# A change to a kernel

A Trainium2 kernel in raw Bass. Each change is traced through the code before it is run; then its result is given, and at the end why.

## The inputs

From the reference program:

~~~python
D_MODEL = 1024
BATCH = 1
SEQ = 2048
DEPTH = 1
D_MIX = D_MODEL
ATTN_WIDTH = D_MIX // 2
SSM_WIDTH = D_MIX - ATTN_WIDTH
QK_NOPE_DIM = 128
QK_ROPE_DIM = 64
V_HEAD_DIM = 128
N_ATTN_HEADS = ATTN_WIDTH // V_HEAD_DIM
Q_RANK = D_MODEL // 4
KV_RANK = D_MODEL // 8
ROPE_THETA = 10000.0
Q_BLOCK = 128
SSM_GROUP_CH = 16
SSM_GROUPS = SSM_WIDTH // SSM_GROUP_CH
SSM_STATE = 64
DT_MIN = 1e-3
DT_MAX = 1e-1
EPS = 1e-6
SPLITS = (Q_RANK, KV_RANK, QK_ROPE_DIM, ATTN_WIDTH, SSM_WIDTH, SSM_WIDTH)
D_IN = sum(SPLITS)
CTX_LEN = 256
GRID_W = 64
HEAD_DIM = 64
ATTN_HEADS = 8
ATTN_KV_HEADS = 2
GQA_GROUP = ATTN_HEADS // ATTN_KV_HEADS
RET_HEADS = 4
RET_QK_DIM = 64
RET_V_DIM = 128
ATTN_WIDTH_2 = ATTN_HEADS * HEAD_DIM
RET_WIDTH = RET_HEADS * RET_V_DIM
MIX_WIDTH = ATTN_WIDTH_2 + RET_WIDTH
PROJ_SIZES = (ATTN_WIDTH_2, ATTN_KV_HEADS * HEAD_DIM, ATTN_KV_HEADS * HEAD_DIM,
              RET_HEADS * RET_QK_DIM, RET_HEADS * RET_QK_DIM, RET_WIDTH, RET_WIDTH)
N_GROUPS = 4
def setup_inputs(seed=0):
    out = dict(first_inputs(seed))
    for name, value in second_inputs(seed + 1).items():
        if name != "x":
            out[name + "_2"] = value
    return out
def setup_inputs(seed=0):
    import zlib
    import numpy as np
    out = dict(_drawn_inputs(seed))
    spreads = {}
    factors = {'s5_lam_re': 64.0,
     'b_glu': 8.0,
     'ctx_2': 4.735,
     'c_ctx_2': 4.066,
     'b_ada_2': 6.044,
     'norm1_g_2': 5.173,
     'attn_q_norm_2': 8.0,
     'attn_k_norm_2': 8.0,
     'ret_gn_g_2': 8.0,
     'ret_gn_b_2': 8.0,
     'norm2_g_2': 4.031,
     'moe_b_grp_2': 8.0,
     'moe_b_exp_2': 27.973}
    for name, (base, spread) in spreads.items():
        noise = np.random.default_rng([zlib.crc32(name.encode()), seed]).standard_normal(out[name].shape)
        drawn = base * np.exp(spread * noise) if base else spread * noise
        out[name] = jnp.asarray(drawn.astype(out[name].dtype))
    for name, factor in factors.items():
        out[name] = (out[name] * factor).astype(out[name].dtype)
    return out
~~~

## The kernel

This version passes the check below. Parts that the changes do not touch are left out, as marked.

~~~python
import math
from contextlib import ExitStack
import numpy as np
import concourse.bass as bass
from concourse import mybir
F32 = mybir.dt.float32
I32 = mybir.dt.int32
F32R = mybir.dt.float32r
ALU = mybir.AluOpType
ACT = mybir.ActivationFunctionType
AX_X = mybir.AxisListType.X
ds = bass.ds
P = 128
# ... lines 14 to 17 left out
NT = SEQ // P
EPS = 1e-6
QR, KVR, RD = 256, 128, 64
# ... lines 21 to 27 left out
NCH = SEQ // T8
NG, GC, NS = 32, 16, 64
# ... lines 30 to 34 left out
def bcast(ap, shape):
    return ap.to_broadcast(shape)
# ... lines 37 to 76 left out
        for sem in self.cleared:
            self.nc.release_semaphore(sem)
        self.spent.extend(self.sems)
    def sb(self, name, shape, dt=F32):
        return self.ctx.enter_context(self.nc.sbuf_tensor(f"{self.stage}_{name}", shape, dt))
    def ps(self, name, shape=(P, BANK), dt=F32):
        return self.ctx.enter_context(self.nc.psum_tensor(f"{self.stage}_{name}", list(shape), dt))
    def sem(self, name):
        self.sems.append(self.nc.alloc_semaphore(f"{self.stage}_{name}"))
        return self.sems[-1]
def in_turn(eng, sem):
    n = [0]
    def do(ins):
        n[0] += 1
        ins.then_inc(sem, 1)
        eng.wait_ge(sem, n[0])
# ... lines 93 to 103 left out
GB = 8
DG = 2 * GB
HG = GB // 2
NDG = 2 * NG
POWERS = T8 + 1
TABLES = ("Bb", "Cf", "Bf", "Cb")
def project_1(nc, I, D, C):
    with ExitStack() as ctx:
# ... lines 112 to 150 left out
        S = {n: k.sem(n) for n in names}
        x_loaded, stored_1, stored_2 = ([k.sem(f"{n}{b}") for b in range(2)] for n in ("x_loaded", "stored_1_", "stored_2_"))
        w_cols = [(0, ZC)] + [(ZC + n * AW, ZC + (n + 1) * AW) for n in range(3)]
        w_loaded = [k.sem(f"w_loaded{n}") for n in range(4)]
# ... lines 155 to 411 left out
        def _(dve):
# ... lines 413 to 415 left out
            def rotate(i, src, dst, heads):
                shape = [P, heads, half]
# ... lines 418 to 433 left out
            def rope_angles():
                shape = [P, NT, RD // 2]
# ... lines 436 to 442 left out
            def power_angles():
                shape = [P, NDG, POWERS]
# ... lines 445 to 476 left out
            def bases():
                shape = [P, NDG, GC]
# ... lines 479 to 493 left out
            def table(c):
                q, what = c // 4, TABLES[c % 4]
                shape = [P, GB, POWERS, GC]
# ... lines 497 to 514 left out
            def angles(m):
                shape = [P, HG, NCH]
# ... lines 517 to 607 left out
def attention(nc, I, C, M, stage, copied, heads, dv, key_tiles, scale, nope, key_sets, sets_of_head, value_parts, parts_of_head, load_query,
              query_dmas, values, out):
    with ExitStack() as ctx:
# ... lines 611 to 643 left out
        S = {n: k.sem(n) for n in names}
# ... lines 645 to 647 left out
        stored = [k.sem(f"stored{b}") for b in range(2)]
# ... lines 649 to 706 left out
        def _(pool):
# ... lines 708 to 725 left out
            def modulation(t):
# ... lines 727 to 732 left out
                shape = [P, 2, KC, P]
# ... lines 734 to 954 left out
def s5(nc, I, D, C, M):
    TURNS = NG // HG
    HD2 = 2 * HG
    with ExitStack() as ctx:
# ... lines 959 to 974 left out
        S = {n: k.sem(n) for n in names}
# ... lines 976 to 1167 left out
        def _(dve):
# ... lines 1169 to 1189 left out
            shape = [GC, NG, GC]
# ... lines 1191 to 1198 left out
def mix_1(nc, I, D, C, M):
    with ExitStack() as ctx:
# ... lines 1201 to 1225 left out
        S = {n: k.sem(n) for n in names}
        loaded, x_loaded, stored, y_loaded = ([k.sem(f"{n}{b}") for b in range(2)] for n in ("loaded", "x_loaded", "stored", "y_loaded"))
# ... lines 1228 to 1329 left out
                dve.scalar_tensor_tensor(flat(tha), flat(tha), 1.0, GA[b][:], ALU.add, ALU.mult).then_inc(S["step"], 1)
# ... lines 1331 to 1340 left out
                dve.tensor_tensor(a[:], a[:], thg[:], ALU.mult).then_inc(S["step"], 1)
# ... lines 1342 to 1381 left out
        def _(act):
# ... lines 1383 to 1390 left out
            def tile(t):
# ... lines 1392 to 1408 left out
                act.activation(sd_a[:], ss_a[:], ACT.Sqrt, bias=eps4[:], scale=4 / AW).then_inc(S["std_ready"], 1)
# ... lines 1410 to 1419 left out
                act.activation(CH[b][:, 0:SM, :].rearrange("p a b -> p (a b)"), pTr[:], ACT.Copy).then_inc(S["ca_ready"], 1)
                act.wait_ge(S["cs_ready"], i + 1)
                act.activation(CH[b][:, SM:KC, :], CS[:], ACT.Copy).then_inc(S["cs_high"], 1)
# ... lines 1423 to 1426 left out
            def weights_high(chunks):
                for c in chunks:
                    act.activation(WH[:, c, :], low_part(c).bitcast(F32), ACT.Copy, scale=out_g[:, c:c + 1]).then_inc(S["w_high"], 1)
# ... lines 1430 to 1488 left out
HR, RV = 4, 128
CTX = 256
NC2 = CTX // P
RW = HR * RV
QA, KA, RQ = HA * HD, HKV * HD, HR * HD
PROJ = QA + 2 * KA + 2 * RQ + 2 * RW
BANKS2 = ((0, 512), (512, 1024), (1024, 1280), (1280, 1792), (1792, 2304))
EARLY = 1
def project_2(nc, I, D, C, M):
    with ExitStack() as ctx:
# ... lines 1499 to 1506 left out
        Z = k.sb("Z", [P, NH + 2 * HR, HD])
        ZR = k.sb("ZR", [P, NH + 2 * HR, HD])
        t1, t2 = k.sb("t1", [P, NH + 2 * HR, HD // 2]), k.sb("t2", [P, NH + 2 * HR, HD // 2])
# ... lines 1510 to 1520 left out
        names = """weights_loaded turn ssq_done std_ready rstd_ready h_ready hT_ps hT_ready z_ps zq_moved zk_moved zr_moved v_moved g_moved
            hss_done hsd_ready hr_ready zn_ready roped tr_ps tr_moved sq_ready rope_1 kr_moved w_high w_split hT_full hT_low v_stored t_stored""".split()
        S = {n: k.sem(n) for n in names}
        x_loaded = [M["x_first_loaded"], k.sem("x_loaded1")]
        w_loaded = M["w_in_2_loaded"] + [k.sem(f"w_loaded{n}") for n in range(EARLY, len(BANKS2))]
# ... lines 1526 to 1547 left out
        def _(sp):
# ... lines 1549 to 1558 left out
            for n in range(EARLY, len(BANKS2)):
                lo, hi = BANKS2[n]
                sp.dma_start(low_part(n).bitcast(F32), w_view[:, :, lo:hi]).then_inc(w_loaded[n], 16)
            def store(t):
# ... lines 1563 to 1567 left out
                sp.dma_start(D["vr"].rearrange("(h p) x -> p h x", p=P)[:, :, ds(t.i * RV, RV)], VR[:].rearrange("p (h d) -> p h d", d=RV)).then_inc(S["v_stored"], 16)
                sp.dma_start(D["gr"].rearrange("(h p) x -> p h x", p=P)[:, :, ds(t.i * RV, RV)], GR[:].rearrange("p (h d) -> p h d", d=RV)).then_inc(S["v_stored"], 16)
# ... lines 1570 to 1636 left out
        def _(act):
            def square_sum(t):
# ... lines 1639 to 1644 left out
                act.activation(std[b][:], ssq[b][:], ACT.Sqrt, bias=C["eps"][:], scale=1 / DM).then_inc(S["std_ready"], 1)
            def modulate(t):
# ... lines 1647 to 1655 left out
                act.activation(HH[b][:], HF[:], ACT.Copy).then_inc(S["hT_ready"], 1)
            def tile(t):
# ... lines 1658 to 1665 left out
                act.activation(VR[:], pZ[3][:], ACT.Copy).then_inc(S["v_moved"], 1)
# ... lines 1667 to 1669 left out
                act.activation(GR[:], pZ[4][:], ACT.Copy).then_inc(S["g_moved"], 1)
# ... lines 1671 to 1673 left out
            def moves(t):
                for n in range(3):
# ... lines 1676 to 1680 left out
                    act.activation(dst.rearrange("p a b -> p (a b)"), (pR, pT[0], pT[1])[n][:, 0:width], ACT.Copy).then_inc(S["tr_moved"], 1)
            act.sem_inc(S["tr_moved"], 1)
            def weights_high(n):
                lo, hi = BANKS2[n]
                act.wait_ge(w_loaded[n], 16)
                act.activation(WH[:, :, lo:hi], low_part(n).bitcast(F32), ACT.Copy).then_inc(S["w_high"], 1)
# ... lines 1687 to 1696 left out
        def _(dve):
            half = HD // 2
            def normalise(t):
                i, b = t.i, t.b
                dve.wait_ge(S["std_ready"], i + 1)
# ... lines 1702 to 1708 left out
            def tile(t):
# ... lines 1710 to 1722 left out
                dve.tensor_copy(Z[:, NH:NH + HR, :].rearrange("p h d -> p (h d)"), pZ[1][:, 2 * KA:BANK]).then_inc(S["zk_moved"], 1)
                dve.wait_ge(S["z_ps"], 5 * i + 3)
                dve.tensor_copy(Z[:, NH + HR:NH + 2 * HR, :].rearrange("p h d -> p (h d)"), pZ[2][:, 0:RQ]).then_inc(S["zr_moved"], 1)
                if not is_last(t):
                    low(after(t))
            def norm_rope(t):
# ... lines 1729 to 1739 left out
                dve.tensor_tensor(Z[:, 0:NH, :], Z[:, 0:NH, :], bcast(hr[:].unsqueeze(2), [P, NH, HD]), ALU.mult).then_inc(S["zn_ready"], 1)
                dve.wait_ge(S["zn_ready"], 2 * i + 1)
                dve.tensor_tensor(Z[:, 0:HA, :], Z[:, 0:HA, :], bcast(gq[:].unsqueeze(1), [P, HA, HD]), ALU.mult)
                dve.tensor_tensor(Z[:, HA:NH, :], Z[:, HA:NH, :], bcast(gk[:].unsqueeze(1), [P, HKV, HD]), ALU.mult).then_inc(S["zn_ready"], 1)
                dve.wait_ge(S["zn_ready"], 2 * i + 2)
                all_h = NH + 2 * HR
# ... lines 1746 to 1749 left out
                else:
                    shape = [P, all_h, half]
                    c = bcast(cos[:, ds(i, 1), :], shape)
                    s = bcast(sin[:, ds(i, 1), :], shape)
# ... lines 1754 to 1762 left out
                dve.tensor_scalar(KR[:], ZR[:, NH + HR:all_h, :].rearrange("p h d -> p (h d)"), 1.0, None, ALU.mult).then_inc(S["kr_moved"], 1)
# ... lines 1764 to 1775 left out
def attention_2(nc, C, D):
# ... lines 1777 to 1786 left out
    scale = HD ** -0.5
    with ExitStack() as ctx:
# ... lines 1789 to 1807 left out
        names = """v_loaded v_ones k_zeros k_rows k_split k_high q_zeros q_high_act q_high q_split max_ps maxed top_ready row_ps row_ready
            v_high v_low p_high p_low s_ps p_ready o_ps rec_ready o_ready zeros_ready yb_zeroed""".split()
        S = {n: k.sem(n) for n in names}
        k_loaded = [k.sem(f"k_loaded{g}") for g in range(HKV)]
        q_loaded = [k.sem(f"q_loaded{b}") for b in range(2)]
        stored = [k.sem(f"stored{b}") for b in range(2)]
        block = ctx.enter_context(nc.Block())
        @block.sync
        def _(sp):
# ... lines 1817 to 1832 left out
            for i in range(NT):
# ... lines 1834 to 1837 left out
                sp.dma_start(D["ao2"].rearrange("(h p) t -> p h t", p=HD)[:, :, i * P:(i + 1) * P], OT[i % 2][:]).then_inc(stored[i % 2], 16)
            for b in range(2):
                sp.wait_ge(stored[b], 16 * (NT // 2))
            sp.wait_ge(S["yb_zeroed"], 16 * (NB - SURE))
        @block.gpsimd
        def _(pool):
# ... lines 1844 to 1846 left out
            for g in range(HKV):
                pool.memset(KL[g][0:HD, :].bitcast(F32), 0.0).then_inc(S["k_zeros"], 1)
            pool.wait_ge(S["k_zeros"], HKV)
# ... lines 1850 to 1862 left out
        def _(pe):
# ... lines 1864 to 1883 left out
            def max_to_row(u):
# ... lines 1885 to 1889 left out
                tr.then_inc(S["row_ps"], 1)
            def scores(t):
# ... lines 1892 to 1902 left out
                pe.matmul(pB[t % 2][:], KL[g][:, tile], QA2[i % 2][:, heads, :], start=False, stop=True).then_inc(S["s_ps"], 1)
            def apply(t):
# ... lines 1905 to 1916 left out
                pe.matmul(pO[u % 2][:], VH[:, j, g, :], low, start=False, stop=last).then_inc(S["o_ps"], 1)
# ... lines 1918 to 1933 left out
        def _(act):
            def row(u):
                c = u * TURNS + NG2
                i, g = divmod(u, HKV)
                act.wait_ge(S["row_ps"], u + 1)
                if u < 2 * HKV:
                    act.wait_ge(S["q_zeros"], 2)
                else:
                    act.wait_ge(S["s_ps"], (u - 2 * HKV + 1) * KT2)
                act.activation(QA2[i % 2][0:1, g * G4:(g + 1) * G4, :].rearrange("p h t -> p (h t)"), pA[c % 2][0:1, 0, :], ACT.Copy).then_inc(S["row_ready"], 1)
            def high_values(g):
                act.activation(VH[:, :, g, :], V1[:, :, g, :], ACT.Copy).then_inc(S["v_high"], 1)
            act.wait_ge(q_loaded[0], 32)
            act.activation(QA2[0][HD:P], RQ[0][HD:P], ACT.Copy).then_inc(S["q_high_act"], 1)
            for g in range(HKV):
                act.wait_ge(k_loaded[g], 32)
                act.activation(KH[g][:], KX[g][:], ACT.Copy).then_inc(S["k_high"], 1)
# ... lines 1951 to 1955 left out
            for t in range(STEPS):
                u, j = divmod(t, KT2)
                act.wait_ge(S["s_ps"], t + 1)
                if t >= RING:
                    act.wait_ge(S["o_ps"], t - RING + 1)
                act.activation(PT[:, t % RING, :], pB[t % 2][:], ACT.Exp, scale=scale).then_inc(S["p_ready"], 1)
                act.wait_ge(S["p_ready"], t + 1)
                act.activation(PH[:, t % RING, :], PT[:, t % RING, :], ACT.Copy).then_inc(S["p_high"], 1)
# ... lines 1964 to 1966 left out
        def _(dve):
# ... lines 1968 to 1970 left out
            def split_queries(i):
                b = i % 2
                dve.wait_ge(q_loaded[b], 32 * (i // 2 + 1))
                if i >= 2:
                    dve.wait_ge(S["s_ps"], (i - 1) * HKV * KT2)
# ... lines 1976 to 1992 left out
            def top_of(u):
                dve.wait_ge(S["maxed"], (u + 1) * NG2)
                if u >= 2:
                    dve.wait_ge(S["row_ps"], u - 1)
                dve.tensor_reduce(top[u % 2][:], part[:], AX_X, ALU.max, negate=True).then_inc(S["top_ready"], 1)
            def finish(u):
                i, g = divmod(u, HKV)
                o = pO[u % 2]
                dve.wait_ge(S["o_ps"], (u + 1) * KT2)
# ... lines 2002 to 2005 left out
                if g == 0 and i >= 2:
                    dve.wait_ge(stored[i % 2], 16 * (i // 2))
# ... lines 2008 to 2024 left out
                if g == 0 and i + 1 < NT:
                    split_queries(i + 1)
            finish(UNITS - 1)
def retention(nc, I, D, C, M):
    with ExitStack() as ctx:
        k = Kit(nc, ctx, "r", C["spent"])
        NTT = NT + NC2
        GRP = NT // 4
        TURNS = 1 + 2 * GRP
        expo = k.sb("expo", [P, 5, P])
        ecol = k.sb("ecol", [P, 5])
        dec, neg, e, l1, lg = (k.sb(n, [P, HR, 3]) for n in ("dec", "neg", "e", "l1", "lg"))
        cols = k.sb("cols", [P, HR, 5])
        DT, DB, XI = (k.sb(n, [P, HR, P]) for n in ("DT", "DB", "XI"))
        gn = k.sb("gn", [P, HR, 2, RV])
        Q, K_ = ([k.sb(f"{n}{b}", [P, SEQ]) for b in range(2)] for n in ("Q", "K"))
        KT = [k.sb(f"KT{b}", [P, NTT, HD]) for b in range(2)]
# ... lines 2042 to 2048 stand in the diff
        W = [k.sb(f"W{b}", [P, KC, BANK]) for b in range(2)]
        alone = k.sb("alone", [P, KC, P])
        b_row, g2, row = (k.sb(n, [P, DM]) for n in ("b_row", "g2", "row"))
        pX = [k.ps(f"pX{b}") for b in range(2)]
# ... lines 2053 to 2059 stand in the diff
        block = ctx.enter_context(nc.Block())
        w_view = I["w_ada"].rearrange("(k p) n -> p k n", p=P)
        def turn_u(h, r):
            return TURNS * h + r
        def turn_s(h, j):
# ... lines 2065 to 2071 stand in the diff
                b = h % 2
                sp.dma_start(KT[b][:].rearrange("p n d -> p (n d)"), D["krt"][h * P:(h + 1) * P, :]).then_inc(kv_loaded[b], 16)
                sp.dma_start(V[b][:].rearrange("p n d -> p (n d)"), D["vr"][h * P:(h + 1) * P, :]).then_inc(kv_loaded[b], 16)
            def load_qk(h):
                b = h % 2
                for half in range(2):
# ... lines 2078 to 2084 stand in the diff
                sp.dma_start(b_row[:], I["b_rows"][:, h, :]).then_inc(S["loaded_b"], 16)
            def store(h):
                sp.wait_ge(S["out_ready"], h + 1)
                sp.dma_start(D["ret"][h * P:(h + 1) * P, :], O[h % 2][:].rearrange("p n d -> p (n d)")).then_inc(stored[h % 2], 16)
            sp.dma_start(dec[:], I["ret_decay"]).then_inc(S["loaded_d"], 16)
            sp.dma_start(ecol[:], I["ret_ecol"]).then_inc(S["loaded_d"], 16)
            sp.dma_start(expo[:], I["ret_expo"]).then_inc(S["loaded_d"], 16)
            load_kv(0)
            sp.wait_ge(S["k_zeros"], 2)
            load_qk(0)
            load_w(0)
            load_w(1)
            load_gate(0)
            load_bias(0)
            sp.dma_start(gn[:], I["ret_gn"]).then_inc(S["loaded_n"], 16)
            sp.dma_start(g2[:], I["g2_row"]).then_inc(S["loaded_n"], 16)
            load_kv(1)
            load_qk(1)
            for h in range(HR):
                if h + 1 < HR:
                    for n in range(2):
                        sp.wait_ge(S["row_ps"], 2 * h + n + 1)
                        load_w(2 * h + 2 + n)
                if h >= 1:
                    store(h - 1)
                sp.wait_ge(S["row_ready"], h + 1)
                sp.dma_start(D["gates"][:, h * DM:(h + 1) * DM], row[:]).then_inc(S["row_stored"], 16)
                if h + 1 < HR:
                    load_bias(h + 1)
                if h + 2 < HR:
                    sp.wait_ge(S["o_ps"], GRP * (h + 1))
# ... lines 2116 to 2122 stand in the diff
                sp.wait_ge(stored[b], 16 * (HR // 2))
            sp.wait_ge(S["row_stored"], 16 * HR)
        @block.scalar
        def _(act):
            act.wait_ge(S["neg_ready"], 1)
            act.activation(e[:], neg[:], ACT.Exp).then_inc(S["e_ready"], 1)
            act.wait_ge(S["e_ready"], 1)
            act.activation(l1[:], e[:], ACT.Ln, bias=C["one"][:]).then_inc(S["l_ready"], 1)
            act.wait_ge(S["lg_ready"], 1)
            for h in range(HR):
                act.activation(cols[:, h, 0:2], ecol[:, 0:2], ACT.Exp, scale=lg[:, h, 0:1])
                act.activation(cols[:, h, 2:4], ecol[:, 2:4], ACT.Exp, scale=lg[:, h, 1:2])
                a = act.activation(cols[:, h, 4:5], ecol[:, 4:5], ACT.Exp, scale=lg[:, h, 2:3])
            a.then_inc(S["cols_ready"], 1)
            for h in range(HR):
                act.activation(DT[:, h, :], expo[:, 0, :], ACT.Exp, scale=lg[:, h, 0:1])
                act.activation(DB[:, h, :], expo[:, 1, :], ACT.Exp, scale=lg[:, h, 1:2])
                a = act.activation(XI[:, h, :], expo[:, 4, :], ACT.Exp, scale=lg[:, h, 2:3])
            a.then_inc(S["exps_ready"], 1)
            def states_moved(h):
                act.wait_ge(S["u_ps"], (1 + GRP) * h + 1)
                if h:
                    act.wait_ge(S["o_ps"], GRP * h)
                src = pX[turn_u(h, 0) % 2]
                act.activation(SS[0:HD, 0, :], src[0:HD, 0:RV], ACT.Copy)
                act.activation(SS[HD:P, NT - 1, :], src[HD:P, 0:RV], ACT.Copy).then_inc(S["u_moved"], 1)
                for j in range(GRP):
                    act.wait_ge(S["u_ps"], (1 + GRP) * h + j + 2)
                    act.activation(UU[:, 4 * j:4 * j + 4, :].rearrange("p a b -> p (a b)"), pX[turn_u(h, j + 1) % 2][:], ACT.Copy).then_inc(S["u_moved"], 1)
            def normalised(h):
                act.wait_ge(S["stats_ready"], 2 * h + 1)
                act.activation(sd[:], aggr[:, :, 1], ACT.Sqrt, bias=C["eps"][:]).then_inc(S["std_ready"], 1)
                act.wait_ge(S["stats_ready"], 2 * h + 2)
                if h >= 2:
                    act.wait_ge(stored[h % 2], 16 * (h // 2))
                for n in range(NT):
                    a = act.activation(O[h % 2][:, n, :], pO[n // 4][:, n % 4 * RV:(n % 4 + 1) * RV], ACT.Identity,
                                       bias=shift[:, n:n + 1], scale=rs[:, n:n + 1])
                    if n % 4 == 3:
                        a.then_inc(S["normed"], 1)
            def gate(h):
# ... lines 2164 to 2170 stand in the diff
                    normalised(h - 1)
                gate(h)
            normalised(HR - 1)
        @block.vector
        def _(dve):
            do = in_turn(dve, S["step"])
            scale = HD ** -0.5
            for b in range(2):
                dve.memset(K_[b][HD:P, :], 0.0).then_inc(S["k_zeros"], 1)
            dve.wait_ge(S["loaded_d"], 48)
            do(dve.tensor_scalar(neg[:], dec[:], -1.0, None, ALU.mult))
            dve.tensor_tensor(neg[:], neg[:], dec[:], ALU.min).then_inc(S["neg_ready"], 1)
            dve.tensor_copy(alone[:], bcast(M["cs"][:, :, 0:1], [P, KC, P])).then_inc(S["alone_ready"], 1)
            dve.wait_ge(S["l_ready"], 1)
            do(dve.tensor_scalar(lg[:], dec[:], 0.0, None, ALU.min))
            dve.tensor_tensor(lg[:], lg[:], l1[:], ALU.subtract).then_inc(S["lg_ready"], 1)
            dve.wait_ge(S["cols_ready"], 1)
            do(dve.tensor_scalar(cols[:, :, 0:4], cols[:, :, 0:4], scale, None, ALU.mult))
            def keys(h):
                x = KT[h % 2]
                dve.wait_ge(kv_loaded[h % 2], 32 * (h // 2 + 1))
                if h:
                    dve.wait_ge(S["u_ps"], (1 + GRP) * h)
# ... lines 2194 to 2196 left out
                last.then_inc(S["kz_ready"], 1)
            def states(h):
                dve.wait_ge(S["u_moved"], (1 + GRP) * (h + 1))
# ... lines 2200 to 2205 left out
                d.then_inc(S["states_ready"], 1)
            def queries(h):
                dve.wait_ge(qk_loaded[h % 2], 48 * (h // 2 + 1))
                if h:
                    dve.wait_ge(S["o_ps"], GRP * h)
                q = Q[h % 2][:].rearrange("p (n i) -> p n i", i=P)
                dve.tensor_tensor(QX[:], q, bcast(XI[:, h:h + 1, :], [P, NT, P]), ALU.mult).then_inc(S["qx_ready"], 1)
            def decayed(h):
                for j in range(GRP):
                    dve.wait_ge(S["s_ps"], GRP * h + j + 1)
                    dve.tensor_tensor(ST[:, 4 * j:4 * j + 4, :], pX[turn_s(h, j) % 2][:].rearrange("p (a b) -> p a b", a=4),
                                      bcast(DT[:, h:h + 1, :], [P, 4, P]), ALU.mult).then_inc(S["s_moved"], 1)
            def modulation_row(h):
                dve.wait_ge(S["row_ps"], 2 * h + 2)
                dve.wait_ge(S["loaded_b"], 16 * (h + 1))
                if h:
                    dve.wait_ge(S["row_stored"], 16 * h)
                if h == 2:
                    do(dve.tensor_tensor(row[:], pR[:].rearrange("p a b -> p (a b)"), b_row[:], ALU.add))
                    dve.scalar_tensor_tensor(row[:], row[:], 1.0, g2[:], ALU.add, ALU.mult).then_inc(S["row_ready"], 1)
                else:
                    dve.tensor_tensor(row[:], pR[:].rearrange("p a b -> p (a b)"), b_row[:], ALU.add).then_inc(S["row_ready"], 1)
            def statistics(h):
                for n in range(NT):
                    if n % 4 == 0:
                        dve.wait_ge(S["o_ps"], GRP * h + n // 4 + 1)
                    last = dve.bn_stats(stats[:, n, :], pO[n // 4][:, n % 4 * RV:(n % 4 + 1) * RV])
                do(last)
# ... lines 2234 to 2253 stand in the diff
                do(dve.scalar_tensor_tensor(x[:], x[:], scale, bcast(expo[:, j:j + 1, :], [P, HR, P]), ALU.mult, ALU.mult))
            do(dve.tensor_tensor(DT[:], DT[:], DB[:], ALU.add))
            for h in range(HR):
                states(h)
                queries(h)
                decayed(h)
                if h:
                    gated(h - 1)
                if h + 1 < HR:
                    keys(h + 1)
                modulation_row(h)
                statistics(h)
            gated(HR - 1)
        @block.tensor
        def _(pe):
            def free(c):
                if c >= 2:
                    h, r = divmod(c - 2, TURNS)
                    if r < 1 + GRP:
                        pe.wait_ge(S["u_moved"], (1 + GRP) * h + r + 1)
                    else:
                        pe.wait_ge(S["s_moved"], GRP * h + r - GRP)
            def products(h):
                v = V[h % 2]
                pe.wait_ge(S["kz_ready"], h + 1)
                pe.wait_ge(kv_loaded[h % 2], 32 * (h // 2 + 1))
                free(turn_u(h, 0))
                for c in range(NC2):
                    mm = pe.matmul(pX[turn_u(h, 0) % 2][:, 0:RV], KZ[:, NT + c, :], v[:, NT + c, :], start=c == 0, stop=c == NC2 - 1)
                mm.then_inc(S["u_ps"], 1)
                for j in range(GRP):
                    free(turn_u(h, j + 1))
                    for n in range(4 * j, 4 * j + 4):
                        mm = pe.matmul(pX[turn_u(h, j + 1) % 2][:, n % 4 * RV:(n % 4 + 1) * RV], KZ[:, n, :], v[:, n, :], start=True, stop=True)
                    mm.then_inc(S["u_ps"], 1)
            def scores(h, j):
# ... lines 2290 to 2293 left out
                mm.then_inc(S["s_ps"], 1)
            def row_piece(h, n):
                pe.wait_ge(w_loaded[n], 16 * (h + 1))
# ... lines 2297 to 2300 left out
                mm.then_inc(S["row_ps"], 1)
            def outputs(h):
                v = V[h % 2]
                pe.wait_ge(S["qx_ready"], h + 1)
                pe.wait_ge(S["states_ready"], h + 1)
                for j in range(GRP):
                    pe.wait_ge(S["s_moved"], GRP * h + j + 1)
                    if h:
                        pe.wait_ge(S["normed"], GRP * (h - 1) + j + 1)
                    for n in range(4 * j, 4 * j + 4):
                        o = pO[j][:, n % 4 * RV:(n % 4 + 1) * RV]
                        pe.matmul(o, ST[:, n, :], v[:, n, :], start=True, stop=False)
                        mm = pe.matmul(o, QX[:, n, :], SS[:, n, :], start=False, stop=True)
                    mm.then_inc(S["o_ps"], 1)
            pe.wait_ge(S["k_zeros"], 2)
            pe.wait_ge(S["alone_ready"], 1)
            for h in range(HR):
                products(h)
                pe.wait_ge(qk_loaded[h % 2], 48 * (h // 2 + 1))
# ... lines 2320 to 2331 left out
NBT = NB + 2
# ... lines 2333 to 2336 left out
def mix_2(nc, I, D, C, M):
    with ExitStack() as ctx:
# ... lines 2339 to 2349 left out
        shift, scale = k.sb("shift", [P, DM]), k.sb("scale", [P, DM])
# ... lines 2351 to 2356 left out
        names = """weights_loaded turn ct_ps ct_ready m_ps gated x2_ready ssq_done std_ready rstd_ready xh_ready h_ps h_ready l_ps l_moved w_high w_split a_high a_split ct_split scaled""".split()
        S = {n: k.sem(n) for n in names}
        loaded, a_loaded, x_loaded, stored = ([k.sem(f"{n}{b}") for b in range(2)] for n in ("loaded", "a_loaded", "x_loaded", "stored"))
        w_loaded = [k.sem(f"w_loaded{h}") for h in range(2)]
# ... lines 2361 to 2369 left out
        def _(sp):
            wait = waiting_sp(sp, S["turn"])
            for b in range(2):
                sp.sem_inc(stored[b], 32)
            def load(t):
                b = t.b
                sp.dma_start(RT[b][:].rearrange("p (h d) -> p h d", d=RV), D["ret"].rearrange("(h p) x -> p h x", p=P)[:, :, ds(t.i * RV, RV)]).then_inc(loaded[b], 16)
# ... lines 2377 to 2382 left out
            def load_weight(h):
                sp.dma_start(w_out[:, :, h * BANK:(h + 1) * BANK], w_view[:, :, h * BANK:(h + 1) * BANK]).then_inc(w_loaded[h], 16)
# ... lines 2385 to 2398 left out
            def store(t):
                wait(S["xh_ready"], t.i + 1)
                sp.dma_start(D["x2"][t.tokens(), :], X2[t.b][:]).then_inc(stored[t.b], 16)
                sp.dma_start(D["h"][t.tokens(), :], XH[t.b][:]).then_inc(stored[t.b], 16)
# ... lines 2403 to 2415 left out
            for b in range(2):
                sp.wait_ge(stored[b], 32 + 32 * (NT // 2))
# ... lines 2418 to 2472 left out
        def _(act):
            def modulate(t):
                if not t.first:
                    act.wait_ge(S["l_ps"], t.i)
                for half in range(2):
                    act.wait_ge(S["h_ps"], 2 * t.i + half + 1)
                    act.activation(HT[:, 4 * half:4 * half + 4, :].rearrange("p a b -> p (a b)"), pH[half][:], ACT.Copy).then_inc(S["h_ready"], 1)
            def branches_moved(t):
# ... lines 2481 to 2484 left out
                act.activation(CH[b][:, 0:QA // P, :], CA[b][:], ACT.Copy).then_inc(S["a_high"], 1)
                act.wait_ge(S["ct_ps"], i + 1)
                act.activation(CH[b][:, QA // P:KC, :].rearrange("p a b -> p (a b)"), pT[:], ACT.Copy).then_inc(S["ct_ready"], 1)
            def tile(t):
# ... lines 2489 to 2496 left out
                act.activation(std[:], ssq[:], ACT.Sqrt, bias=C["eps"][:], scale=1 / DM).then_inc(S["std_ready"], 1)
            def weights_high(h):
                act.wait_ge(w_loaded[h], 16)
                for c in range(KC):
                    act.activation(WH[:, c, h * BANK:(h + 1) * BANK], w_out[:, c, h * BANK:(h + 1) * BANK], ACT.Copy).then_inc(S["w_high"], 1)
# ... lines 2502 to 2508 left out
        def _(dve):
# ... lines 2510 to 2523 left out
            def tile(t):
# ... lines 2525 to 2528 left out
                dve.wait_ge(stored[b], 32 * t.n + 32)
# ... lines 2530 to 2535 left out
                dve.wait_ge(S["std_ready"], i + 1)
# ... lines 2537 to 2550 left out
def dispatch(nc, I, D, C, M):
    with ExitStack() as ctx:
# ... lines 2553 to 2560 left out
        within, before, place = (k.sb(n, [P, NT, NE]) for n in ("within", "before", "place"))
        rev4, rev8, blocks_c, upper, token, rows = (M["constants"][n] for n in DISPATCH_CONSTANTS)
        mult = k.sb("mult", [P, NE, NT])
# ... lines 2564 to 2572 left out
        names = "loaded exp1_in exp1 exp2_in exp2 step chosen ranks first_known w_loaded tokens_in rows_in listed".split()
        S = {n: k.sem(n) for n in names}
# ... lines 2575 to 2579 left out
        def _(sp):
# ... lines 2581 to 2583 left out
            for n in ("gate", "up"):
                src = I["moe_w_" + n].rearrange("e (p k) n -> p e (k n)", p=P)
                sp.dma_start(M["W"][n][0][:].unsqueeze(1), src[:, ds(first, 1), :]).then_inc(S["w_loaded"], 16)
            sp.wait_ge(S["w_loaded"], 32)
# ... lines 2588 to 2607 left out
        def _(dve):
            do = in_turn(dve, S["step"])
            tt = lambda out, a, b, op: do(dve.tensor_tensor(out, a, b, op))
            dve.wait_ge(M["constants_loaded"], 16 * len(DISPATCH_CONSTANTS))
            def first_of(out, values, top, rev, scratch, n):
                shape = [P, NT, n]
                tt(scratch, values, bcast(top.unsqueeze(2), shape), ALU.is_equal)
                tt(scratch, scratch, bcast(rev[:].unsqueeze(1), shape), ALU.mult)
                do(dve.tensor_reduce(s1["w"][:], scratch, AX_X, ALU.max))
                tt(out, scratch, bcast(s1["w"][:].unsqueeze(2), shape), ALU.is_equal)
            gmax = s1["gmax"][:]
            do(dve.tensor_reduce(gmax, gl, AX_X, ALU.max))
            dve.tensor_tensor(g1[0][:], gl, bcast(gmax.unsqueeze(2), [P, NT, NGRP]), ALU.subtract).then_inc(S["exp1_in"], 1)
# ... lines 2621 to 2624 left out
            for g in range(NGRP):
                d = dve.tensor_tensor(e4[:, :, g, :], el[:, :, g, :], bcast(g1[1][:, :, g:g + 1], [P, NT, EPG]), ALU.mult)
# ... lines 2627 to 2636 left out
            for oh, m in ((oh1, M1), (oh2, M2)):
                for g in range(NGRP):
                    d = dve.tensor_tensor(m[:, :, g * EPG:(g + 1) * EPG], oh[:], bcast(g1[1][:, :, g:g + 1], [P, NT, EPG]), ALU.mult)
# ... lines 2640 to 2654 left out
            tt(cmp_[:], bcast(cnt[:].unsqueeze(2), [P, NE, NT]), mult[:], ALU.is_gt)
# ... lines 2656 to 2660 left out
            tt(place[:], place[:], bcast(start[:].unsqueeze(1), [P, NT, NE]), ALU.add)
# ... lines 2662 to 2665 left out
            tt(cmpb[:], bcast(blocks_c[:].unsqueeze(2), [P, NBT, NE]), bcast(last[:].unsqueeze(1), [P, NBT, NE]), ALU.is_ge)
# ... lines 2667 to 2677 left out
            shape = [P, 2 * NT, NBT]
            tt(in_block[:], bcast(flat(of_block).unsqueeze(2), shape), bcast(blocks_c[:].unsqueeze(1), shape), ALU.is_equal)
            for n in range(2):
                d = dve.tensor_tensor(in_block[:, n * NT:(n + 1) * NT, :], in_block[:, n * NT:(n + 1) * NT, :],
                                      bcast(token[:].unsqueeze(2), [P, NT, NBT]), ALU.mult)
            d.then_inc(S["tokens_in"], 1)
            for q in range(4):
                js = slice(8 * q, 8 * q + 8)
                dve.tensor_tensor(in_row[:, js, :], bcast(flat(of_row)[:, js].unsqueeze(2), [P, 8, P]), bcast(rows[:].unsqueeze(1), [P, 8, P]),
# ... lines 2687 to 2689 left out
def experts(nc, I, D, C, M):
    with ExitStack() as ctx:
# ... lines 2692 to 2694 left out
        W = M["W"]
# ... lines 2696 to 2705 left out
        names = "turn t_ps xt_high xt_low g_ps u_ps th_ready silu_ready hh_ready ht_ps ht_high ht_low d_ps y_ready".split()
        S = {n: k.sem(n) for n in names}
        w_high, w_low = ({n: k.sem(f"{what}_{n}") for n in kinds} for what in ("w_high", "w_low"))
        w_loaded = {n: [k.sem(f"w_loaded_{n}{b}") for b in range(len(W[n]))] for n in kinds}
        x_loaded, stored = ([k.sem(f"{n}{b}") for b in range(2)] for n in ("x_loaded", "stored"))
# ... lines 2711 to 2719 left out
        def raw_loaded(n, t):
            return (w_loaded["up"][t.b], 16 * t.n + 16) if n == "up" else (w_loaded[n][0], 16 * t.i + 16)
        @block.sync
        def _(sp):
            wait = waiting_sp(sp, S["turn"])
            for b in range(2):
                sp.sem_inc(stored[b], 16)
# ... lines 2727 to 2733 left out
            def store(t):
                wait(S["y_ready"], t.i + 2)
                sp.dma_start(D["yb"][ds(t.i * P, P), :], Y[t.b][:]).then_inc(stored[t.b], 16)
            for n in ("gate", "up"):
                sp.sem_inc(w_loaded[n][0], 16)
# ... lines 2739 to 2746 left out
            def skipped(t):
                i, before = t.i, t.before()
                wait(w_loaded["down"][0], 16 * i)
                sp.sem_inc(w_loaded["down"][0], 16)
                wait(w_loaded["up"][1 - t.b], 16 * after(t).n)
                sp.sem_inc(w_loaded["up"][1 - t.b], 16)
                wait(stored[before.b], 16 * before.n + 16)
                sp.sem_inc(stored[before.b], 16)
                wait(w_loaded["gate"][0], 16 * i + 32)
                sp.sem_inc(w_loaded["gate"][0], 16)
            tiles_in_use(sp, NB, in_use, tile, skipped)
            sp.wait_ge(w_loaded["gate"][0], 16 * (NB + 2))
            sp.wait_ge(w_loaded["up"][0], 16 * (NB // 2 + 1))
            sp.wait_ge(w_loaded["up"][1], 16 * (NB // 2 + 1))
            sp.wait_ge(w_loaded["down"][0], 16 * NB)
# ... lines 2762 to 2767 left out
            sp.wait_ge(stored[0], 16 + 16 * (NB // 2 + 1))
            sp.wait_ge(stored[1], 16 + 16 * (NB // 2))
# ... lines 2770 to 2782 left out
        def _(pe):
# ... lines 2784 to 2813 left out
            def tile(t):
# ... lines 2815 to 2833 left out
                gate_up(t, pU, "up", XH, WL, last=True).then_inc(S["u_ps"], 1)
            def skipped(t):
                i = t.i
                pe.wait_ge(S["u_ps"], i)
# ... lines 2838 to 2844 left out
                pe.sem_inc(S["u_ps"], 1)
# ... lines 2846 to 2853 left out
        def _(act):
            def high(n, t):
                act.wait_ge(*raw_loaded(n, t))
                act.activation(WH[n][:], raw(n, t)[:], ACT.Copy).then_inc(w_high[n], 1)
            def move(t):
                act.wait_ge(S["t_ps"], t.i + 1)
                act.activation(XH[t.b][:].rearrange("p a b -> p (a b)"), pT[:].rearrange("p a b -> p (a b)"), ACT.Copy).then_inc(S["xt_high"], 1)
            def move_hidden(t):
                act.wait_ge(S["ht_ps"], t.i + 1)
                act.wait_ge(S["d_ps"], t.i + 1)
                act.activation(HTH[:].rearrange("p a b -> p (a b)"), pH[:], ACT.Copy).then_inc(S["ht_high"], 1)
            def results(t):
                act.wait_ge(stored[t.b], 16 * t.n + 16)
                act.wait_ge(S["d_ps"], t.i + 2)
                act.activation(Y[t.b][:], pD[:].rearrange("p a b -> p (a b)"), ACT.Copy).then_inc(S["y_ready"], 1)
            def tile(t):
                i = t.i
                if not t.first:
                    act.wait_ge(S["u_ps"], i)
# ... lines 2873 to 2878 left out
                act.activation(TH[:], pG[:], ACT.Tanh, scale=0.5).then_inc(S["th_ready"], 1)
# ... lines 2880 to 2953 left out
def combine(nc, I, D, C, M, out):
    with ExitStack() as ctx:
        k = Kit(nc, ctx, "c", C["spent"])
        DEEP = 8
# ... lines 2958 to 2965 left out
        S = {n: k.sem(n) for n in names}
        y1_loaded, y2_loaded, stored = ([k.sem(f"{n}{b}") for b in range(DEEP)] for n in ("y1_loaded", "y2_loaded", "stored"))
# ... lines 2968 to 3027 left out
                dve.scalar_tensor_tensor(Y1[b][:], X2[i], rstd[:, i:i + 1], final_g[:], ALU.mult, ALU.mult).then_inc(S["out_ready"], 1)
# ... lines 3029 to 3040 left out
    D = {}
# ... lines 3042 to 3049 left out
        D[name] = nc.dram_tensor("between_" + name, [rows, cols], F32, kind="Internal").ap()
# ... lines 3051 to 3118 left out
    I = {n: c(inp[n][0]) for n in ("x", "w_in", "w_uq", "w_ukv", "w_glu", "w_out")}
# ... lines 3120 to 3153 left out
        I[n] = c(inp[n + "_2"][0])
# ... lines 3155 to 3179 left out
    I = {n: nc.dram_tensor("in_" + n, a.shape, mybir.dt.from_np(a.dtype), kind="ExternalInput").ap() for n, a in arrays.items()}
# ... lines 3181 to 3184 left out
~~~

## The check

Each version is built for the chip and then run in the instruction-level simulator with its race detector on. The run must end, and the outputs must be finite and agree with the reference within bounds. A version can fail by a data race, a semaphore race, a deadlock, NaN or inf, wrong values, a read of memory that it has not written, or a refusal by the build. The simulator fills memory that was never written with NaN and refuses most reads of bytes that still belong to an earlier tile.

## Change 1, to the kernel above

~~~diff
--- before.py
+++ after.py
@@ -2042,7 +2042,8 @@
         V = [k.sb(f"V{b}", [P, NTT, RV]) for b in range(2)]
         O = [k.sb(f"O{b}", [P, NT, RV]) for b in range(2)]
         KZ = k.sb("KZ", [P, NTT, 2 * HD])
-        G, TG = k.sb("G", [P, NT, RV]), k.sb("TG", [P, NT, RV])
+        G = [k.sb(f"G{b}", [P, NT, RV]) for b in range(2)]
+        TG = k.sb("TG", [P, NT, RV])
         QX, UU, SS, ST = (k.sb(n, [P, NT, P]) for n in ("QX", "UU", "SS", "ST"))
         stats, aggr = k.sb("stats", [P, NT, 6]), k.sb("aggr", [P, NT, 2])
         sd, rs, shift = (k.sb(n, [P, NT]) for n in ("sd", "rs", "shift"))
@@ -2053,7 +2054,7 @@
         pR = k.ps("pR", (P, 2, BANK))
         pO = [k.ps(f"pO{b}") for b in range(GRP)]
         names = """loaded_d loaded_n loaded_g loaded_b k_zeros neg_ready e_ready l_ready lg_ready exps_ready step cols_ready kz_ready u_ps u_moved
-            s_ps s_moved qx_ready states_ready o_ps normed stats_ready std_ready gate_ready tg_ready out_ready alone_ready row_ps
+            s_ps s_moved qx_ready states_ready o_ps normed stats_ready std_ready gate_ready gn_halved gate_times tg_ready shift_gated tg_gained out_ready alone_ready row_ps
             row_ready row_stored""".split()
         S = {n: k.sem(n) for n in names}
         kv_loaded, qk_loaded, w_loaded, stored = ([k.sem(f"{n}{b}") for b in range(2)] for n in ("kv_loaded", "qk_loaded", "w_loaded", "stored"))
@@ -2065,7 +2066,20 @@
             return TURNS * h + 1 + GRP + j
         @block.gpsimd
         def _(pool):
+            shape = [P, NT, RV]
             k.clear_spent(pool)
+            pool.wait_ge(S["gn_halved"], 1)
+            for h in range(HR):
+                g = G[h % 2][:]
+                if h < HR - 1:
+                    pool.wait_ge(S["gate_ready"], h + 1)
+                    pool.tensor_tensor(TG[:], TG[:], g, ALU.mult).then_inc(S["gate_times"], 1)
+                    pool.wait_ge(S["gate_times"], h + 1)
+                    pool.tensor_tensor(TG[:], TG[:], g, ALU.add).then_inc(S["tg_ready"], 1)
+                pool.wait_ge(S["tg_ready"], h + 1)
+                pool.tensor_tensor(g, TG[:], bcast(gn[:, h, 1:2, :], shape), ALU.mult).then_inc(S["shift_gated"], 1)
+                pool.wait_ge(S["shift_gated"], h + 1)
+                pool.tensor_tensor(TG[:], TG[:], bcast(gn[:, h, 0:1, :], shape), ALU.mult).then_inc(S["tg_gained"], 1)
         @block.sync
         def _(sp):
             def load_kv(h):
@@ -2078,7 +2092,7 @@
                     sp.dma_start(Q[b][half * HD:(half + 1) * HD, :], D["qkr"][h * HD:(h + 1) * HD, 0:SEQ]).then_inc(qk_loaded[b], 16)
                 sp.dma_start(K_[b][0:HD, :], D["qkr"][RQ + h * HD:RQ + (h + 1) * HD, 0:SEQ]).then_inc(qk_loaded[b], 16)
             def load_gate(h):
-                sp.dma_start(G[:].rearrange("p n d -> p (n d)"), D["gr"][h * P:(h + 1) * P, 0:NT * RV]).then_inc(S["loaded_g"], 16)
+                sp.dma_start(G[h % 2][:].rearrange("p n d -> p (n d)"), D["gr"][h * P:(h + 1) * P, 0:NT * RV]).then_inc(S["loaded_g"], 16)
             def load_w(n):
                 sp.dma_start(W[n % 2][:], w_view[:, :, 2 * DM + n * BANK:2 * DM + (n + 1) * BANK]).then_inc(w_loaded[n % 2], 16)
             def load_bias(h):
@@ -2116,7 +2130,8 @@
                     load_kv(h + 2)
                     load_qk(h + 2)
                 if h + 1 < HR:
-                    sp.wait_ge(S["tg_ready"], h + 1)
+                    if h:
+                        sp.wait_ge(S["out_ready"], h)
                     load_gate(h + 1)
             store(HR - 1)
             for b in range(2):
@@ -2164,7 +2179,10 @@
                 act.wait_ge(S["loaded_g"], 16 * (h + 1))
                 if h:
                     act.wait_ge(S["out_ready"], h)
-                act.activation(TG[:], G[:], ACT.Tanh, scale=0.5).then_inc(S["gate_ready"], 1)
+                act.activation(TG[:], G[h % 2][:], ACT.Tanh, scale=0.5).then_inc(S["gate_ready"], 1)
+                if h == 0:
+                    act.wait_ge(S["loaded_n"], 32)
+                    act.activation(gn[:], gn[:], ACT.Copy, scale=0.5).then_inc(S["gn_halved"], 1)
             for h in range(HR):
                 states_moved(h)
                 if h:
@@ -2234,20 +2252,18 @@
                 for n in range(NT):
                     last = dve.bn_aggr(aggr[:, n, :], stats[:, n, :])
                 last.then_inc(S["stats_ready"], 1)
-                dve.wait_ge(S["gate_ready"], h + 1)
-                dve.scalar_tensor_tensor(TG[:], TG[:], 1.0, G[:], ALU.add, ALU.mult).then_inc(S["tg_ready"], 1)
+                if h == HR - 1:
+                    dve.wait_ge(S["gate_ready"], h + 1)
+                    dve.scalar_tensor_tensor(TG[:], TG[:], 1.0, G[h % 2][:], ALU.add, ALU.mult).then_inc(S["tg_ready"], 1)
                 dve.wait_ge(S["std_ready"], h + 1)
                 do(dve.reciprocal(rs[:], sd[:]))
                 dve.scalar_tensor_tensor(shift[:], aggr[:, :, 0], -1.0, rs[:], ALU.mult, ALU.mult).then_inc(S["stats_ready"], 1)
             def gated(h):
                 o = O[h % 2][:]
-                if h == 0:
-                    dve.wait_ge(S["loaded_n"], 32)
                 dve.wait_ge(S["normed"], GRP * (h + 1))
-                dve.wait_ge(S["tg_ready"], h + 1)
-                do(dve.tensor_tensor(o, o, bcast(gn[:, h, 0:1, :], [P, NT, RV]), ALU.mult))
-                do(dve.tensor_tensor(o, o, bcast(gn[:, h, 1:2, :], [P, NT, RV]), ALU.add))
-                dve.scalar_tensor_tensor(o, o, 0.5, TG[:], ALU.mult, ALU.mult).then_inc(S["out_ready"], 1)
+                dve.wait_ge(S["tg_gained"], h + 1)
+                do(dve.tensor_tensor(o, o, TG[:], ALU.mult))
+                dve.tensor_tensor(o, o, G[h % 2][:], ALU.add).then_inc(S["out_ready"], 1)
             keys(0)
             dve.wait_ge(S["exps_ready"], 1)
             for j, x in ((2, DT), (3, DB)):
~~~

### Trace

1. Hunks in order.
 - Buffers: `G` becomes `G0`, `G1`, each [P, 16, 128] F32; `TG` stays single.
 - Names: `gn_halved gate_times shift_gated tg_gained` are added.
 - Pool block: four multiplies/adds per head on `TG`, `G[h % 2]` and `gn`; the `TG` build only for h < 3.
 - `load_gate(h)`: writes `G[h % 2]`, still counting on the one semaphore `loaded_g`.
 - SP loop: the wait `tg_ready >= h + 1` before `load_gate(h + 1)` becomes `out_ready >= h`, only for h >= 1.
 - ACT `gate`: reads `G[h % 2]`; at h = 0 it also waits `loaded_n >= 32` and halves `gn` in place.
 - DVE `statistics`: the `TG` build is kept only for h = 3.
 - DVE `gated`: the waits on `loaded_n` and `tg_ready` go; it waits `tg_gained` and does `o*TG + G`.

2. Space. One more `G` is 16*128*4 = 8192 bytes per partition. The stage's printed tensors come to:
 - small tables 2900; DT/DB/XI 6144; gn 4096
 - Q and K_ 32768; KT 9216; V 18432; O 16384; KZ 9216
 - G and TG 24576; QX/UU/SS/ST 32768; stats to shift 704
 - W 32768; alone 4096; rows 12288

 The sum is 206356. The Trainium skill's SBUF page gives about 208 KiB usable, leaving about 6,500 bytes. The tensors held in `C` and `M` are in left-out lines, so the full total cannot be formed; no overflow is shown.

3. Arithmetic. The old result is (o*g + b) * 0.5 * (tanh + 1)*G. The pool computes tanh*G, then adds G, giving T = (tanh + 1)*G. Then `G` becomes T*b/2 and `TG` becomes T*g/2, since `gn` was halved once. `gated` gives o*T*g/2 + T*b/2. The values agree. For h = 3 the DVE makes the same T.

4. Pool legality and chaining. All operands are SBUF F32 with three dims, the `gn` slice having a zero-step middle dim; no PSUM is touched. The Trainium skill's GPSIMD page warns that consecutive Pool instructions are no barrier between cores. Each one here waits on its predecessor: `gate_times >= h + 1`, `tg_ready >= h + 1`, `shift_gated >= h + 1`. The next head opens with `gate_ready >= h + 1`; ACT's write there followed `out_ready >= h`, which followed `tg_gained >= h`. For h = 3 the wait is `tg_ready >= 4`, met only by DVE's increment after pool's three. That increment follows `gate_ready >= 4`, hence gate(3)'s `out_ready >= 3`, hence pool's third round. The two incrementers are ordered.

5. Does removing `loaded_n >= 32` from `gated(0)` expose `g2` in `modulation_row(2)`? DVE passes `tg_gained >= 1` in `gated(0)` during trip h = 1. Pool got there through `gn_halved >= 1`, and ACT through `loaded_n >= 32`, both DMAs in full. `g2` is first read at trip h = 2, so the chain covers it. `gn` itself is read only by pool, after the halving.

6. Reuse of `TG` and `G`. ACT's tanh of head h waits `out_ready >= h`, so DVE's read of `TG` in `gated(h - 1)` is finished. `load_gate(2)` overwrites `G[0]` after `out_ready >= 1`, which is DVE's last read of `G[0]`, itself after pool's write of it. `load_gate(3)` over `G[1]` waits `out_ready >= 2`. `load_gate(1)` writes fresh `G[1]`. The memory side of the double buffer is sound, provided the loads are recognised correctly.

7. Cycles. `statistics(3)` waits `gate_ready >= 4`; gate(3) needs `out_ready >= 3` from `gated(2)`, which DVE issues earlier in trip 3. `gated(2)` needs normed 12 (ACT normalised(2), before gate(3)) and `tg_gained >= 3` (gate(2)). gate(0)'s new wait on `loaded_n` is fed by DMAs SP issues before its head loop. SP's `out_ready >= 1` at h = 1 comes after `store(0)` has already waited for it. No cycle appears.

8. Can `loaded_g >= 16` in `gate(0)` be met by more than one set of increments? SP issues `load_gate(0)` before the head loop, and `load_gate(1)` at the end of trip h = 0. Both do `then_inc(S["loaded_g"], 16)`. Formerly SP waited `tg_ready >= 1`, which implied that ACT had passed `loaded_g >= 16`. Now for h = 0 that spot has no wait, so the other waits of SP's trip 0 must be examined:
 - `row_ps >= 1` and `>= 2`: PE row pieces of head 0, fed by `w_loaded`.
 - `row_ready >= 1`: DVE `modulation_row(0)`, after `states(0)`, `queries(0)`, `decayed(0)`, `keys(1)`; it waits `row_ps` and `loaded_b`.
 - `o_ps >= 4`: PE `outputs(0)`, which waits `qx_ready`, `states_ready`, `s_moved`; `states_ready` needs `u_moved >= 5` from ACT `states_moved(0)`.

 ACT issues `states_moved(0)` before `gate(0)`, so none of these requires ACT to have passed `loaded_g`. PE's caller lines are partly left out, but the next head's states cannot be needed first: `states_moved(1)` itself waits `o_ps >= 4`.

9. Does the shared queue order the two loads? The Trainium skill's DMA page says a DMA's 16 increments come from engines finishing independently, that completion is not FIFO per issuing engine, and that two in-flight DMAs on one semaphore can pass a wait early. So with `load_gate(0)` at, say, 12 of 16, four completions of `load_gate(1)` meet ACT's `loaded_g >= 16`, and the tanh could read part of `G[0]` unlanded. Real time makes this unlikely, because SP's trip 0 is long, but no wait rules it out.

10. Later trips. At h = 1, `load_gate(2)` follows `out_ready >= 1`, `o_ps >= 8` and `row_ready >= 2`. `out_ready >= 1` needs gate(0), normalised(0) and the pool's head 0. `o_ps >= 8` needs `states_moved(1)` and `normed`, both placed before `gate(1)` on ACT. `gate(1)`'s wait `loaded_g >= 32` is therefore again not ordered before `load_gate(2)`'s increments. At h = 2, `load_gate(3)` follows `out_ready >= 2`, and `gate(2)`'s wait of 48 is likewise open. Other double-buffered loads in this stage (`kv_loaded`, `qk_loaded`, `w_loaded`) have one semaphore per buffer; `loaded_g` does not.

11. Weighing. Values, buffer reuse, pool chaining and progress all hold on the printed lines. The open fault is the single `loaded_g` with two gate loads in flight: the unordered increments of `load_gate(1)` against ACT's wait for 16 exist in the program on every schedule, and would be met first as a semaphore race at head 0. A consequent data race on `G[0]` is only possible in timing. The unseen SBUF held in `C` and `M` remains a smaller risk. The expectation is a semaphore-race report.

Verdict before the run: it fails with a semaphore race (chance of passing: 18 in 100).

### Result

The version failed with a semaphore race.

~~~text
SemaphoreRace: SP (I-21823) increments semaphore 200:r_loaded_g from 32 to 48 and is not ordered after Activation (I-21922)'s wait for it >= 32, which can be met by SP (I-21806) (incremented it to 32) and also by this update: on hardware the wait may pass after either.
~~~

## Trying a fix

Step 10 found this: SP (I-21823) is `load_gate(2)`, taking `r_loaded_g` from 32 to 48, and Activation (I-21922) is `gate(1)`, waiting for 32, the count I-21806, `load_gate(1)`, reaches. A repair must order every load after the preceding gate's wait; `gate_ready` does so without another semaphore.

~~~diff
--- before.py
+++ after.py
@@ -2131,6 +2131,5 @@
                     load_qk(h + 2)
                 if h + 1 < HR:
-                    if h:
-                        sp.wait_ge(S["out_ready"], h)
+                    sp.wait_ge(S["gate_ready"], h + 1)
                     load_gate(h + 1)
             store(HR - 1)
~~~

`gate_ready >= h + 1` follows ACT's wait for `16 * (h + 1)`, so the next 16 increments come after it, at heads 0, 1 and 2 alike. For h >= 1 it also implies `out_ready >= h`, which protects the reused `G`. The gate being waited for needs only loads and stores SP issued earlier, so no cycle appears. Space and semaphore counts stay the same. A fault hidden behind the first report, in the pool chain or values, is the remaining risk. Chance of passing: 90 in 100.

The patched version passed the check.

The patched version passed, though it was not run on a chip. The wait cures the fault and keeps both `G` buffers, but each load now starts after the preceding tanh, giving up their overlap; that is slightly more order than needed. "A repair must order every load after the preceding gate's wait" is too strong: a semaphore per buffer would let `load_gate(h + 1)` go unordered against `gate(h)`. The same fault stood at head 2, where `load_gate(3)` was unordered against `gate(2)`'s wait for 48; the new wait covers it too.

## Why change 1 failed

The deciding rule is this: a later increment that could also meet a wait must be ordered after that wait, or after the increments that it counted. Before the change, `sp.wait_ge(S["tg_ready"], h + 1)` gave that order, since `tg_ready` followed `gate_ready`, which followed ACT's wait on `loaded_g`.

The Trainium skill's DMA page says two DMAs in flight on one semaphore can pass a wait early, so a chip could compute tanh on an incomplete `G[1]`. That harm was not run.

The trace in hindsight. Step 10 names the reported pair, and step 9 supplies the mechanism. Step 11's "would be met first as a semaphore race at head 0" is false against the message, whose increment and wait belong to head 1. Step 8 is right that nothing orders `load_gate(1)` after `gate(0)`'s wait, but the increments which that wait counts do come first. SP issues `load_bias(0)` after `load_gate(0)` on the same queue, and both cover 128 partitions, so both run on the same 16 engines. Each engine's increment lands only after that engine's earlier writes, so `loaded_b >= 16` in `modulation_row(0)` means that all 16 increments of `load_gate(0)` have landed. SP waits `row_ready >= 1` before it issues `load_gate(1)`, so the head-0 pair is safe. Step 9's "no wait rules it out", with its example of 12 of 16, is therefore false at head 0, and so is step 11's open fault of two gate loads in flight there. At head 1 no such chain exists: `load_bias(1)` is issued before `load_gate(1)`. Step 2's sum of 206356 recounts correctly, but its sizes for `W` and `alone` rest on the left-out `KC`. The patched version keeps the extra `G` and passes, which settles the doubt about space.

To carry over. When a buffer written by DMA is doubled and the wait that kept one load in flight is dropped, check whether the next load's increments on the shared completion semaphore are still ordered after the consumer's wait, or after the increments which that wait counts; if neither holds, restore that order with a wait or give each buffer its own semaphore.
